# A change to a kernel

A Trainium2 kernel in raw Bass. Each change is traced through the code before it is run; then its result is given, and at the end why.

## The inputs

From the reference program:

~~~python
D_MODEL = 2048
BATCH = 1
SEQ = 256
DEPTH = 1
CHUNK = 64
Q_BLOCK = 128
HEAD_DIM = 128
FOX_HEADS = 6
FOX_W = FOX_HEADS * HEAD_DIM
DIFF_HEADS = 4
DIFF_DIM = 64
DIFF_VDIM = 2 * DIFF_DIM
DIFF_QK_W = DIFF_HEADS * 2 * DIFF_DIM
DIFF_W = DIFF_HEADS * DIFF_VDIM
SWA_HEADS = 6
SWA_KV_HEADS = 2
SWA_REP = SWA_HEADS // SWA_KV_HEADS
SWA_W = SWA_HEADS * HEAD_DIM
SWA_KV_W = SWA_KV_HEADS * HEAD_DIM
SWA_WINDOW = 128
WINDOW_CHUNKS = SWA_WINDOW // CHUNK
REL_BUCKETS = 32
REL_MAX_DIST = 128
REL_HEADS = DIFF_HEADS + SWA_HEADS
D_FF = -(-8 * D_MODEL // (3 * 256)) * 256
N_BRANCH = 3
EPS = 1e-6
NEG = -1e30
SPLIT_SIZES = [FOX_W, FOX_W, FOX_W, FOX_HEADS,
               DIFF_QK_W, DIFF_QK_W, DIFF_W,
               SWA_W, SWA_KV_W, SWA_KV_W]
IN_W = sum(SPLIT_SIZES)
SPLIT_POINTS = [int(v) for v in np.cumsum(SPLIT_SIZES)[:-1]]
kernel_name = "hybrid_gated_fox_diff_swa_block"
_drawn_inputs = setup_inputs
def setup_inputs(seed: int = 0) -> dict:
    key = jax.random.key(seed)
    ks = jax.random.split(key, 24)
    def nrm(k, shape, scale):
        return jax.random.normal(k, shape, jnp.float32) * scale
    L, D = DEPTH, D_MODEL
    return {
        "x": nrm(ks[0], (BATCH, SEQ, D), 1.0),
        "w_in": nrm(ks[1], (L, D, IN_W), D ** -0.5),
        "b_forget": 2.0 + nrm(ks[2], (L, FOX_HEADS), 0.5),
        "lambda_q1": nrm(ks[3], (L, DIFF_DIM), 0.1),
        "lambda_k1": nrm(ks[4], (L, DIFF_DIM), 0.1),
        "lambda_q2": nrm(ks[5], (L, DIFF_DIM), 0.1),
        "lambda_k2": nrm(ks[6], (L, DIFF_DIM), 0.1),
        "diff_subln_g": 1.0 + nrm(ks[7], (L, DIFF_VDIM), 0.02),
        "swa_sinks": nrm(ks[8], (L, SWA_HEADS), 0.5),
        "rel_bias_table": nrm(ks[9], (REL_BUCKETS, REL_HEADS), 0.5),
        "w_branch_fox": nrm(ks[10], (L, FOX_W, D), FOX_W ** -0.5),
        "w_branch_diff": nrm(ks[11], (L, DIFF_W, D), DIFF_W ** -0.5),
        "w_branch_swa": nrm(ks[12], (L, SWA_W, D), SWA_W ** -0.5),
        "w_gate": nrm(ks[13], (L, D, N_BRANCH * D), D ** -0.5),
        "b_gate": nrm(ks[14], (L, N_BRANCH * D), 0.02),
        "w_out": nrm(ks[15], (L, D, D), D ** -0.5),
        "norm_mix_g": 1.0 + nrm(ks[16], (L, D), 0.02),
        "norm_ffn_g": 1.0 + nrm(ks[17], (L, D), 0.02),
        "w_ffn_gate": nrm(ks[18], (L, D, D_FF), D ** -0.5),
        "w_ffn_up": nrm(ks[19], (L, D, D_FF), D ** -0.5),
        "w_ffn_down": nrm(ks[20], (L, D_FF, D), D_FF ** -0.5),
        "norm_final_g": 1.0 + nrm(ks[21], (D,), 0.02),
    }
def setup_inputs(seed=0):
    import zlib
    import numpy as np
    out = dict(_drawn_inputs(seed))
    spreads = {}
    factors = {'lambda_q1': 4.603,
     'lambda_k1': 3.342,
     'lambda_q2': 64.0,
     'diff_subln_g': 6.039,
     'swa_sinks': 64.0,
     'b_gate': 8.0,
     'norm_mix_g': 3.323,
     'norm_ffn_g': 4.182,
     'norm_final_g': 7.631}
    for name, (base, spread) in spreads.items():
        noise = np.random.default_rng([zlib.crc32(name.encode()), seed]).standard_normal(out[name].shape)
        drawn = base * np.exp(spread * noise) if base else spread * noise
        out[name] = __import__('jax').numpy.asarray(drawn.astype(out[name].dtype))
    for name, factor in factors.items():
        out[name] = (out[name] * factor).astype(out[name].dtype)
    return out
~~~

## The kernel

This version passes the check below. Parts that the changes do not touch are left out, as marked.

~~~python
from contextlib import ExitStack
import numpy as np
import concourse.bass as bass
from concourse import mybir
F32 = mybir.dt.float32
F32R = mybir.dt.float32r
ALU = mybir.AluOpType
ACT = mybir.ActivationFunctionType
AX = mybir.AxisListType
P = 128
SEQ = 256
HALVES = SEQ // P
# ... lines 13 to 18 left out
DIFF_Q = FOX_F + FOX
# ... lines 20 to 26 left out
BUCKETS, MAX_DIST = 32, 128
REL_HEADS = DIFF + SWA
RELS = 3 * P - 1
PWS = [DIFF_Q // 5] * 6 + [470] * 4
PWS += [IN_W - sum(PWS)]
PB = len(PWS)
PCOL = [sum(PWS[:b]) for b in range(PB)]
REST = IN_W - DIFF_Q
CB = 512
NCB = D // CB
BRANCHES = 3
# ... lines 38 to 44 stand in the diff
BU = KT // 2
U_GATE = PB * BU
GATE_UNITS = (BRANCHES + 1) * BU
U_OUT = U_GATE + NCB * GATE_UNITS
# ... lines 49 to 64 left out
BIAS_AT, FORGET_AT = 40, 40
class At:
    def __init__(self, i, j=None, stride=0):
        self.i, self.j, self.stride = i, j, stride
    def plus(self, k):
        return At(self.i + k, self.j, self.stride)
    def count(self, per=1, times=1, plus=0):
        base = times * (self.i // per) + plus
        return base if self.j is None else self.j * (times * self.stride // per) + base
class Lin:
    def __init__(self, base, j=None, step=0):
        self.base, self.j, self.step = base, j, step
    def plus(self, k):
        v = self.base + k
        return v if self.j is None else self.j * self.step + v
# ... lines 80 to 92 left out
def build(nc, x_d, w_in, b_forget, lq1, lk1, lq2, lk2, subln_g, sinks, rel_table, w_fox, w_diff, w_swa,
          w_gate, b_gate, w_out, mix_g, ffn_g, w_fg, w_fu, w_fd, final_g, consts, onehot, out_d):
    scratch = nc.dram_tensor("rel_rows", (REL_HEADS, RELS), F32, kind="Internal").ap()
    items = attention_items()
    with ExitStack() as ctx:
        def sb(name, shape, dt=F32, where=ctx):
            return where.enter_context(nc.sbuf_tensor(name, shape, dt))
        def sem(name):
            return ctx.enter_context(nc.semaphore(name))
        xbuf = sb("xbuf", [P, HALVES * D])
        hT_hi = sb("hT_hi", [P, KT, SEQ], F32R)
        hT_lo = sb("hT_lo", [P, KT, SEQ], F32R)
        yT_hi = sb("yT_hi", [P, KT, SEQ], F32R)
        yT_lo = sb("yT_lo", [P, KT, SEQ], F32R)
# ... lines 107 to 109 left out
        ident = sb("ident", [P, P])
        gcol = sb("gcol", [P, 2, KT])
        stat = sb("stat", [P, 320])
        with ExitStack() as early:
            proj_fox = sb("proj_fox", [P, HALVES, DIFF_Q], where=early)
            cst = sb("cst", [P, 1408], where=early)
            bt = sb("bt", [P, REL_HEADS, SEQ], where=early)
            proj_rest = sb("proj_rest", [P, HALVES, REST], where=early)
        with ExitStack() as late:
# ... lines 119 to 121 left out
            mT_hi = sb("mT_hi", [P, KT, SEQ], F32R, where=late)
            mT_lo = sb("mT_lo", [P, KT, SEQ], F32R, where=late)
# ... lines 124 to 136 left out
        def proj(h, c, n=P):
            if isinstance(c, int) and c >= DIFF_Q:
                return proj_rest[:, h, c - DIFF_Q:c - DIFF_Q + n]
            return proj_fox[:, h, bass.ds(c, n)]
        anti = cst[:, 0:128]
        neg_tri = cst[:, 128:640].rearrange("p (t q) -> p t q", t=2)
        mask_fox, mask_diff, mask_swa = (cst[:, 640 + 256 * i:896 + 256 * i] for i in range(3))
        btf = bt[:, :, :].rearrange("p h k -> p (h k)")
# ... lines 145 to 151 stand in the diff
        sc = [[xbuf[:, 1024 + 384 * (2 * i + m):1408 + 384 * (2 * i + m)] for m in range(2)] for i in range(2)]
        pT = [xbuf[:, 2560 + 384 * i:2944 + 384 * i] for i in range(2)]
        ytok = [xbuf[:, 3328 + 256 * i:3584 + 256 * i] for i in range(2)]
        junk_a = xbuf[:, 3840:3968]
# ... lines 156 to 166 left out
        ss = cols(HALVES * NCB)
        var, lnv, rst, tmp = (cols(2) for _ in range(4))
        assert used[0] <= 320
        acc = [[ctx.enter_context(nc.psum_tensor(f"acc{p}{h}", [P, CB], F32)) for h in range(HALVES)]
# ... lines 171 to 177 stand in the diff
        rows_ready, rows_stored, flipped_landed = sem("rows_ready"), sem("rows_stored"), sem("flipped_landed")
        head_landed = sem("head_landed")
        raw_landed = [sem(f"raw_landed{i}") for i in range(RAW)]
        bias_landed = [sem(f"bias_landed{b}") for b in range(BRANCHES)]
        hi_ready, lo_ready, unit_used = sem("hi_ready"), sem("lo_ready"), sem("unit_used")
        turned, turned_hi, turned_lo = sem("turned"), sem("turned_hi"), sem("turned_lo")
        proj_act, proj_dve = sem("proj_act"), sem("proj_dve")
        squared, var_ready, root_ready, rstd_ready = (sem(n) for n in ("squared", "var_ready", "root_ready", "rstd_ready"))
        vec_made, bt_turned, bt_ready = sem("vec_made"), sem("bt_turned"), sem("bt_ready")
        z_saved, gate_ready, branch_read, merge_step, m_ready = (
            sem(n) for n in ("z_saved", "gate_ready", "branch_read", "merge_step", "m_ready"))
        x_added, silu_ready, hidden_ready = (
            sem(n) for n in ("x_added", "silu_ready", "hidden_ready"))
        gained = sem("gained")
        down_done = sem("down_done")
        out_dve, out_act, out_stored, fin_landed = (
            sem(n) for n in ("out_dve", "out_act", "out_stored", "fin_landed"))
        dve_step, act_step = sem("dve_step"), sem("act_step")
        lam_dots, lam_exps, zf_ready, ez_ready, logf_ready, negc_made, negc_ready = (
            sem(n) for n in ("lam_dots", "lam_exps", "zf_ready", "ez_ready", "logf_ready", "negc_made", "negc_ready"))
        at_T, at_Tev, at_S, at_max, at_exp, at_norm, at_PT, at_PTev, at_PV, at_hi, at_lo = (
            sem(n) for n in ("at_T", "at_Tev", "at_S", "at_max", "at_exp", "at_norm", "at_PT", "at_PTev",
                             "at_PV", "at_hi", "at_lo"))
        y_squared, y_var, y_root, y_ready, y_turned = (
            sem(n) for n in ("y_squared", "y_var", "y_root", "y_ready", "y_turned"))
# ... lines 203 to 206 left out
        def _(sp):
            xv = x_d[0, :, :].rearrange("(h p) d -> p h d", p=P)
            def chunk(u, w, k, cols_, width=CB, part=None):
                slot = (u.i // 2) % RAW
                if u.i // 2 >= RAW and not (part and part[0]):
                    sp.wait_ge(lo_ready, u.count(plus=2 - 2 * RAW))
                first, tiles = part or (0, 4)
                sp.dma_start(raw[:, slot, first:first + tiles, 0:width], k_tiles(w)[:, k:k + tiles, cols_])\
                    .then_inc(raw_landed[slot], 32 * tiles // 4)
# ... lines 216 to 232 stand in the diff
                load_proj(At(6 * BU, j, BU), j * PWS[6] + PCOL[6], PWS[6])
            load_proj(At(10 * BU), PCOL[10], PWS[10])
            def load_gates(u, n, first):
                for b in range(BRANCHES):
                    for c in range(4):
                        chunk(u.plus(BU * b + 2 * c), w_gate, 4 * c, bass.ds(n * CB + b * D, CB))
                    if not first:
                        sp.wait_ge(z_saved, Lin(2 * (b + 1) - 2 * BRANCHES, n, 2 * BRANCHES).plus(0))
                    elif b == 0:
                        sp.wait_ge(at_lo, FOX)
                    bg = b_gate[0:1, bass.ds(n * CB + b * D, CB)].broadcast_to([P, CB])
                    sp.dma_start(gbias[:, b, :], bg).then_inc(bias_landed[b], 16)
                tiles = [(w, k) for w, kt in zip((w_fox, w_diff, w_swa), BRANCH_K) for k in range(0, kt, 2)]
                for c in range(4):
                    uc = u.plus(BRANCHES * BU + 2 * c)
                    (w0, k0), (w1, k1) = tiles[2 * c], tiles[2 * c + 1]
                    if w0 is w1:
                        chunk(uc, w0, k0, bass.ds(n * CB, CB))
                    else:
                        chunk(uc, w0, k0, bass.ds(n * CB, CB), part=(0, 2))
                        chunk(uc, w1, k1, bass.ds(n * CB, CB), part=(2, 2))
            load_gates(At(U_GATE), 0, True)
            sp.wait_ge(at_lo, NITEMS)
            for n in range(NCB):
                sp.dma_start(x[:, :, n * CB:(n + 1) * CB], xv[:, :, n * CB:(n + 1) * CB]).then_inc(x_again, 16)
            with sp.Fori(1, NCB) as n:
                load_gates(At(U_GATE, n, GATE_UNITS), n, False)
            with sp.Fori(0, NCB) as n:
                for c in range(4):
                    chunk(At(U_OUT + 2 * c, n, BU), w_out, 4 * c, bass.ds(n * CB, CB))
            def load_ffn(u, w, f):
                for c in range(4):
                    chunk(u.plus(2 * c), w, 4 * c, bass.ds(f * CB, CB))
            def load_down(u, f):
                for c in range(NCB):
                    slot = (u.i // 2 + c) % RAW
                    sp.wait_ge(lo_ready, u.count(plus=2 * c + 2 - 2 * RAW))
                    src = w_fd[0, bass.ds(f * CB, CB), :].rearrange("(t p) n -> p t n", p=P)
                    sp.dma_start(raw[:, slot, :, :], src[:, :, c * CB:(c + 1) * CB]).then_inc(raw_landed[slot], 32)
            load_ffn(At(U_FFN), w_fg, 0)
            load_ffn(At(U_FFN + BU), w_fu, 0)
            with sp.Fori(0, FB - 2) as j:
# ... lines 275 to 281 left out
            sp.dma_start(fin_g[:, :], final_g.rearrange("(a n) -> a n", a=1).broadcast_to([P, D]))\
                .then_inc(fin_landed, 16)
            ov = out_d[0, :, :].rearrange("(h p) d -> p h d", p=P)
            for h in range(HALVES):
                for n in range(NCB):
                    if h == 0 or n % 2 == 0:
                        sp.wait_ge(out_dve, n + 1 if h == 0 else NCB + n // 2 + 1)
                    else:
                        sp.wait_ge(out_act, n // 2 + 1)
                    sp.dma_start(ov[:, h, n * CB:(n + 1) * CB], x[:, h, n * CB:(n + 1) * CB]).then_inc(out_stored, 16)
            sp.wait_ge(out_stored, 16 * HALVES * NCB)
        @block.gpsimd
        def _(pool):
            with nc.allow_non_contiguous_dma(reason="a gain with channels on partitions"):
# ... lines 296 to 314 stand in the diff
                hi, lo = w_hi[:, u.i % RING], w_lo[:, u.i % RING]
                pe.wait_ge(hi_ready, u.count(plus=1))
                for k in range(2):
                    for h in range(HALVES):
                        for i, xs in enumerate((xh, xl)):
                            nc.tensor.matmul(acc[pair][h][:, 0:width], xs[:, kts[k], h * P:(h + 1) * P],
                                             hi[:, k, 0:width], start=first and k == 0 and i == 0, stop=False)
                pe.wait_ge(lo_ready, u.count(plus=1))
                for k in range(2):
                    for h in range(HALVES):
                        mm = nc.tensor.matmul(acc[pair][h][:, 0:width], xh[:, kts[k], h * P:(h + 1) * P],
                                              lo[:, k, 0:width], start=False, stop=last_ and k == 1)
                mm.then_inc(unit_used, 1)
            def turn(src, pair):
                for kt in range(4):
                    for h in range(HALVES):
                        at = (kt % 2) * SEQ + h * P
                        mm = nc.tensor.transpose(acc[pair][kt // 2][:, at:at + P], src[:, h, kt * P:(kt + 1) * P],
# ... lines 333 to 360 stand in the diff
                o = acc[2][1]
                nc.tensor.matmul(o[:, 0:FOX], neg_tri[:, 0, 0:P], lf[:, 0, :], start=True, stop=True)
                nc.tensor.matmul(o[:, FOX:2 * FOX], neg_tri[:, 0, P:2 * P], lf[:, 0, :], start=True, stop=False)
                nc.tensor.matmul(o[:, FOX:2 * FOX], neg_tri[:, 1, P:2 * P], lf[:, 1, :], start=False, stop=True)\
                    .then_inc(negc_made, 1)
            def scores(k, i):
# ... lines 367 to 375 left out
                nc.tensor.matmul(o[:, 0:P], t[r, 0:P], t[r, SEQ:SEQ + P], start=True, stop=not fox)
# ... lines 377 to 380 left out
                mm = nc.tensor.matmul(o[:, P:3 * P], t[r, P:2 * P], t[r, SEQ:2 * SEQ], start=True, stop=not fox)
                if fox:
                    nc.tensor.matmul(o[:, P:3 * P], l0, neg_tri[:, 0, :], start=False, stop=False)
                    mm = nc.tensor.matmul(o[:, 2 * P:3 * P], l1, neg_tri[:, 1, P:2 * P], start=False, stop=True)
                mm.then_inc(at_S, 1)
            def part_a(s):
                if 0 <= s - 3 < NITEMS and items[s - 3][0] == "diff":
# ... lines 388 to 390 left out
                    for h in range(HALVES):
                        mm = nc.tensor.transpose(acc[3][0][:, h * P:(h + 1) * P], ytok[k % 2][:, h * P:(h + 1) * P],
                                                 ident[:, :])
                    mm.then_inc(y_turned, 1)
                if s < NITEMS:
# ... lines 396 to 401 left out
                    for i, c in enumerate((qc, kc)):
                        for h in range(HALVES):
                            at = i * SEQ + h * P
                            mm = nc.tensor.transpose(acc[2][0][:, at:at + P], proj(h, c), ident[:, :])
                    mm.then_inc(at_T, 1)
                if two_maps(s - 1):
                    scores(s - 1, 1)
                if 0 <= s - 2 < NITEMS:
# ... lines 410 to 418 left out
                    if kind == "diff":
                        nc.tensor.matmul(o[:, 0:P], t[:, 0:P], v0, start=True, stop=True)
                        nc.tensor.matmul(o[:, P:2 * P], t[:, P:2 * P], v0, start=True, stop=False)
                        mm = nc.tensor.matmul(o[:, P:2 * P], t[:, 2 * P:3 * P], v1, start=False, stop=True)
                    else:
                        nc.tensor.matmul(o[:, 0:2 * P], v0, t[:, 0:2 * P], start=True, stop=False)
                        mm = nc.tensor.matmul(o[:, P:2 * P], v1, t[:, 2 * P:3 * P], start=False, stop=True)
                    mm.then_inc(at_PV, 1)
# ... lines 427 to 431 left out
            def turn_probabilities(k):
                if 0 <= k < NITEMS:
# ... lines 434 to 438 left out
                    p = sc[k % 2][0]
                    for i in range(3):
                        mm = nc.tensor.transpose(acc[3][0][:, i * P:(i + 1) * P], p[:, i * P:(i + 1) * P], ident[:, :])
                    mm.then_inc(at_PT, 1)
# ... lines 443 to 454 stand in the diff
                if u - 1 in STEP_AT:
# ... lines 456 to 462 stand in the diff
                proj_block(At(BU, j, 2 * BU), PROJ_PAIR[1], PWS[0])
                proj_block(At(2 * BU, j, 2 * BU), PROJ_PAIR[0], PWS[0])
            for b in range(5, PB):
                proj_block(At(b * BU), PROJ_PAIR[b % 2], PWS[b], attention)
            def gates(u, n, first):
                nth = Lin(0, n, 2 * BRANCHES) if not first else Lin(0)
                for b in range(BRANCHES):
                    if first and b < 2:
# ... lines 471 to 476 left out
                    for i in range(BU):
                        unit(u.plus(b * BU + i), GATE_PAIR[b], hT_hi, hT_lo, (2 * i, 2 * i + 1), i == 0, i == BU - 1)
                        if b == 0 and i == 1 and not first:
                            pe.wait_ge(m_ready, Lin(0, n, 2).plus(0))
                            pe.wait_ge(turned_lo, Lin(2 * TURN_M - 2, n, 2).plus(0))
                            turn(merged, 3)
                        if first:
                            attention(u.i + b * BU + i)
                for i, (b, k) in enumerate(BRANCH_UNITS):
                    if k == 0:
# ... lines 487 to 491 left out
                        if first:
# ... lines 493 to 498 left out
            for n in range(NCB):
# ... lines 500 to 503 left out
                for i in range(BU):
                    if n == 0 and i in (0, 6):
                        pe.wait_ge(turned_lo, 2 * TURN_X - (2 if i == 0 else 0))
# ... lines 507 to 510 left out
                    elif i == 1:
                        pe.wait_ge(x_added, HALVES * n)
                        pe.wait_ge(turned_lo, 2 * (TURN_X + n - 1))
                        turn(x[:, :, (n - 1) * CB:n * CB], 3)
            def down(u, added):
                for c, pair in enumerate((2, 1, 2, 3)):
# ... lines 517 to 527 left out
            def last_x_split(i):
                if i in (0, 6):
                    pe.wait_ge(turned_lo, 2 * TURN_A - (2 if i == 0 else 0))
# ... lines 531 to 541 left out
            with pe.Fori(0, FB - 2) as j:
# ... lines 543 to 549 left out
                pe.wait_ge(turned_lo, j * 2 + 2 * TURN_A + 2)
# ... lines 551 to 555 left out
            def turn_last_but_one(i):
                if i == 1:
                    turn_hidden(2 * (FB - 1), Lin(before))
            up_or_gate(At(U_LAST), 0, turn_last_but_one)
            up_or_gate(At(U_LAST + BU), 1)
            pe.wait_ge(turned_lo, 2 * TURN_A + 2 * (FB - 1))
            for c, pair in enumerate(LAST_DOWN_PAIR):
# ... lines 563 to 570 left out
                if c == 0:
                    turn_hidden(2 * FB, Lin(before))
            pe.wait_ge(turned_lo, 2 * TURN_A + 2 * FB)
            for h in range(HALVES):
                for c in range(NCB):
# ... lines 576 to 578 left out
                    for i in range(2):
# ... lines 580 to 583 left out
                        for k in range(2):
                            kt = 4 + 2 * i + k
                            for j, ys in enumerate((yT_hi, yT_lo)):
# ... lines 587 to 590 left out
                        for k in range(2):
                            mm = nc.tensor.matmul(o[:, :], yT_hi[:, 4 + 2 * i + k, h * P:(h + 1) * P], lo[:, k, :],
                                                  start=False, stop=i == 1 and k == 1)
                    mm.then_inc(down_done, 1)
        @block.scalar
        def _(act):
            def split(u, width=CB, halves=False):
                r = (u.i // 2) % RAW
                if halves and u.i == 0:
                    act.wait_ge(head_landed, 16)
                elif halves or u.i % 2 == 0:
                    act.wait_ge(raw_landed[r], u.count(2 * RAW, 32, 32))
                if RING <= u.i and (u.j is not None or u.i < UNITS - RING):
                    act.wait_ge(unit_used, u.count(plus=1 - RING))
                half = 2 * (u.i % 2)
                nc.scalar.activation(ring(w_hi, w_hi_end, u)[:, :, 0:width], raw[:, r, half:half + 2, 0:width], ACT.Copy)\
                    .then_inc(hi_ready, 1)
            def turn_hi(seen, pair, dst, gain=None):
                for b in range(2):
                    act.wait_ge(turned, seen.plus(b + 1))
                    if gain is None:
                        op = nc.scalar.activation(dst(2 * b, 2), acc[pair][b][:, :].rearrange("p (k t) -> p k t", k=2),
                                                  ACT.Copy)
                    else:
                        for k in range(2):
                            op = nc.scalar.activation(dst(2 * b + k, 1)[:, 0, :], acc[pair][b][:, k * SEQ:(k + 1) * SEQ],
                                                      ACT.Copy, scale=gain(2 * b + k))
                    op.then_inc(turned_hi, 1)
            def hT_at(n):
                return lambda kt, m: hT_hi[:, 4 * n + kt:4 * n + kt + m, :]
            def gain(row, n):
                return lambda kt: gcol[:, row, 4 * n + kt:4 * n + kt + 1]
# ... lines 623 to 627 left out
                                         accum_out=ss[:, h * NCB + n:h * NCB + n + 1]).then_inc(squared, 1)
            def root(k, h=slice(0, HALVES)):
                act.wait_ge(var_ready, k + 1)
                nc.scalar.activation(lnv[:, h], var[:, h], ACT.Ln).then_inc(act_step, 1)
# ... lines 632 to 650 stand in the diff
                    act.wait_ge(lam_dots, 2)
                    nc.scalar.activation(lame, lam2, ACT.Exp).then_inc(lam_exps, 1)
                    root(0)
            def proj_ticks(u, col, width, then=None, after=None):
                for i in range(BU):
                    split(u.plus(i + RING), (width, then or width)[i // 4])
# ... lines 657 to 660 left out
                nc.scalar.activation(proj(0, col, width), acc[PROJ_PAIR[(u.i // BU) % 2]][0][:, 0:width], ACT.Copy,
# ... lines 662 to 670 left out
            def exps(k, i):
# ... lines 672 to 674 left out
                for h, (a, b) in enumerate(((0, P), (P, 3 * P))):
# ... lines 676 to 681 left out
            def part_a(s):
                if 0 <= s - 3 < NITEMS and items[s - 3][0] == "diff":
                    act.wait_ge(y_turned, s - 3 - FOX + 1)
                    nc.scalar.activation(yT_hi[:, items[s - 3][5], :], acc[3][0][:, 0:SEQ], ACT.Copy,
                                         scale=sub_g).then_inc(at_hi, 1)
                if s < NITEMS:
# ... lines 688 to 694 left out
                    nc.scalar.activation(qkT[s % 2][:, 0:SEQ], acc[2][0][:, 0:SEQ], ACT.Copy, scale=scale)
                    nc.scalar.activation(qkT[s % 2][:, SEQ:], acc[2][0][:, SEQ:], ACT.Copy).then_inc(at_Tev, 1)
                if two_maps(s - 1):
                    exps(s - 1, 1)
                if 0 <= s - 2 < NITEMS:
# ... lines 700 to 708 left out
                    else:
                        nc.scalar.activation(yT_hi[:, items[k][5], :], o[:, 0:SEQ], ACT.Copy).then_inc(at_hi, 1)
# ... lines 711 to 727 left out
            def attention(u):
                if u == FORGET_AT + 1:
# ... lines 730 to 766 left out
            def ffn_ticks(u, body, first, f):
                for i in range(body):
# ... lines 769 to 779 left out
                    if i == BU - 1:
                        act.wait_ge(unit_used, u.count(plus=BU))
                        act.wait_ge(rstd_ready, 2)
                        if not first:
# ... lines 784 to 790 left out
            for i in range(FFN_UNITS):
                split(At(U_LAST + i + RING))
                if i == 2:
                    turn_hi(Lin(2 * TURN_A + 2 * (FB - 2)), 3, lambda kt, m: yT_hi[:, kt:kt + m, :])
# ... lines 795 to 801 left out
                if i == 2 * BU + 2:
                    turn_hi(Lin(2 * TURN_A + 2 * (FB - 1)), 3, lambda kt, m: yT_hi[:, 4 + kt:4 + kt + m, :])
            for i in range(RING):
                split(At(UNITS - RING + i))
# ... lines 806 to 821 left out
        def _(dve):
# ... lines 823 to 827 left out
            def split(u, width=CB):
                r = (u.i // 2) % RAW
                half = 2 * (u.i % 2)
                dve.wait_ge(hi_ready, u.count(plus=1))
                nc.vector.tensor_tensor(ring(w_lo, w_lo_end, u)[:, :, 0:width], raw[:, r, half:half + 2, 0:width],
                                        ring(w_hi, w_hi_end, u)[:, :, 0:width].bitcast(F32), ALU.subtract).then_inc(lo_ready, 1)
            def turn_lo(seen, pair, dst, hi, gain=None):
                for b in range(2):
                    dve.wait_ge(turned_hi, seen.plus(b + 1))
                    if gain is None:
                        op = nc.vector.tensor_tensor(dst(2 * b, 2), acc[pair][b][:, :].rearrange("p (k t) -> p k t", k=2),
                                                     hi(2 * b, 2).bitcast(F32), ALU.subtract)
                    else:
                        for k in range(2):
                            op = nc.vector.scalar_tensor_tensor(
                                out=dst(2 * b + k, 1)[:, 0, :], in0=acc[pair][b][:, k * SEQ:(k + 1) * SEQ],
                                scalar=gain(2 * b + k), in1=hi(2 * b + k, 1)[:, 0, :].bitcast(F32),
                                op0=ALU.mult, op1=ALU.subtract)
                    op.then_inc(turned_lo, 1)
            def at_of(t, n):
                return lambda kt, m: t[:, 4 * n + kt:4 * n + kt + m, :]
            def gain(row, n):
                return lambda kt: gcol[:, row, 4 * n + kt:4 * n + kt + 1]
# ... lines 851 to 855 left out
            def variance(k):
                dve.wait_ge(squared, HALVES * NCB * (k + 1))
                link(nc.vector.reduce_sum(tmp, ss.rearrange("p (h n) -> p h n", h=HALVES), AX.X))
                nc.vector.tensor_scalar(var, tmp, 1.0 / D, EPS, ALU.mult, ALU.add).then_inc(var_ready, 1)
# ... lines 860 to 875 stand in the diff
                    link(nc.vector.tensor_tensor(lamv[:, 2, :], lamv[:, 2, :], lamv[:, 3, :], ALU.mult))
                    nc.vector.reduce_sum(lam2[:, 0:1], lamv[:, 0, :], AX.X).then_inc(lam_dots, 1)
                    nc.vector.reduce_sum(lam2[:, 1:2], lamv[:, 2, :], AX.X).then_inc(lam_dots, 1)
                    variance(0)
                if i == 7:
                    dve.wait_ge(lam_exps, 1)
                    link(nc.vector.tensor_tensor(neglam, lame[:, 1:2], lame[:, 0:1], ALU.subtract))
                    link(nc.vector.tensor_scalar(neglam, neglam, -LAM_INIT, None, ALU.add))
                    link(nc.vector.tensor_scalar(sub_g, sub_g, 1.0 - LAM_INIT, None, ALU.mult))
                    rstd(0)
            def proj_ticks(u, col, width, then=None, after=None):
                for i in range(BU):
                    split(u.plus(i + RING), (width, then or width)[i // 4])
# ... lines 889 to 892 left out
                nc.vector.tensor_scalar(proj(1, col, width), acc[PROJ_PAIR[(u.i // BU) % 2]][1][:, 0:width],
                                        rst[:, 1:2], None, ALU.mult).then_inc(proj_dve, 1)
            def bias_masks(groups):
                for g in groups:
                    dve.wait_ge(bt_turned, g + 1)
                    mask = mask_diff if 2 * g < DIFF else mask_swa
                    nc.vector.tensor_tensor(bt[:, 2 * g:2 * g + 2, :],
                                            acc[2 + g % 4 // 2][g % 2][:, :].rearrange("p (h k) -> p h k", h=2),
                                            mask.rearrange("p (a k) -> p a k", a=1).broadcast_to([P, 2, SEQ]),
                                            ALU.add).then_inc(bt_ready, 1)
            def forget_inputs():
                dve.wait_ge(small_landed, SMALL)
# ... lines 905 to 918 left out
            def maxima(k, i):
# ... lines 920 to 924 left out
                for h, (a, b, c) in enumerate(((0, P, P), (P, 3 * P, 0))):
                    col = 2 * m + h
                    if kind == "fox":
                        op = nc.vector.scalar_tensor_tensor(
                            out=t[:, a:b], in0=o[:, a:b], scalar=negc[:, h * FOX + head:h * FOX + head + 1],
                            in1=mask_fox[:, c:SEQ], op0=ALU.add, op1=ALU.add)
                    else:
                        row = head if kind == "diff" else DIFF + head
                        start = sink_c[:, head:head + 1] if kind == "swa" else -3.0e38
                        op = nc.vector.tensor_tensor_reduce(
                            out=t[:, a:b], in0=o[:, a:b], in1=bt[:, row, c:SEQ], scale=1.0, scalar=start,
# ... lines 936 to 944 left out
            def normed(k):
# ... lines 946 to 954 left out
                if kind == "diff":
                    link(nc.vector.tensor_scalar(ylam, rinv[:, 2 * m + 2:2 * m + 4], neglam, None, ALU.mult))
                    for h, (a, b) in enumerate(((0, P), (P, 3 * P))):
                        op = nc.vector.tensor_scalar(t[1][:, a:b], t[1][:, a:b], ylam[:, h:h + 1], None, ALU.mult)
                    link(op)
                    for h, (a, b) in enumerate(((0, P), (P, 3 * P))):
# ... lines 961 to 963 left out
                else:
                    for h, (a, b) in enumerate(((0, P), (P, 3 * P))):
# ... lines 966 to 969 left out
            def part_a(s):
                if 0 <= s - 3 < NITEMS and items[s - 3][0] == "diff":
                    k = s - 3
                    dve.wait_ge(at_hi, k + 1)
                    nc.vector.scalar_tensor_tensor(out=yT_lo[:, items[k][5], :], in0=acc[3][0][:, 0:SEQ], scalar=sub_g,
# ... lines 975 to 980 left out
                if 0 <= s - 2 < NITEMS:
# ... lines 982 to 985 left out
                    else:
                        dve.wait_ge(at_hi, k + 1)
                        nc.vector.tensor_tensor(yT_lo[:, items[k][5], :], acc[3][1][:, 0:SEQ],
# ... lines 989 to 1000 left out
            def attention(u):
                if u == BIAS_AT + 1:
                    bias_masks(range(4))
                if u == BIAS_AT + 4:
                    bias_masks((4,))
                if u == FORGET_AT:
# ... lines 1007 to 1013 stand in the diff
                if u - 1 in STEP_AT:
                    part_b(STEP_AT.index(u - 1))
            proj_ticks(At(0), 0, PWS[0], after=first_block)
            dve.wait_ge(vec_made, 1)
            nc.vector.tensor_copy(rows, acc[2][0][0:REL_HEADS, 0:RELS]).then_inc(rows_ready, 1)
            with dve.Fori(0, 2) as j:
                proj_ticks(At(BU, j, 2 * BU), j * (2 * PWS[0]) + PWS[0], PWS[0])
                proj_ticks(At(2 * BU, j, 2 * BU), j * (2 * PWS[0]) + 2 * PWS[0], PWS[0])
            for b in range(5, PB):
                proj_ticks(At(b * BU), PCOL[b], PWS[b], (PWS + [CB])[b + 1], attention)
            def gate_ticks(u, n, first):
                nth = Lin(0) if first else Lin(0, n, 2 * BRANCHES)
                step4 = Lin(0) if first else Lin(0, n, 4)
                nth3 = Lin(0) if first else Lin(0, n, BRANCHES)
                for i in range(GATE_UNITS):
                    split(u.plus(i + RING))
                    if first:
                        attention(u.i + i)
                    if i == 2 and not first:
                        turn_lo(Lin(2 * TURN_M - 2, n, 2), 3, lambda kt, m: mT_lo[:, bass.ds(4 * n - 4 + kt, m), :],
                                lambda kt, m: mT_hi[:, bass.ds(4 * n - 4 + kt, m), :])
                    if i % BU == BU - 1 and i < BRANCHES * BU:
                        b = i // BU
                        dve.wait_ge(unit_used, u.count(plus=i + 1))
                        dve.wait_ge(bias_landed[b], 16 if first else n * 16 + 16)
# ... lines 1039 to 1043 left out
                    if at >= 0 and BRANCH_UNITS[at][1] + 2 == BRANCH_K[BRANCH_UNITS[at][0]]:
# ... lines 1045 to 1051 left out
                        if b:
                            for h in range(HALVES):
                                dve.wait_ge(branch_read, nth.plus(2 * b + h + 1))
                                if b == 2:
                                    dve.wait_ge(merge_step, Lin(0, step4.j, 2).plus(h + 1))
                                nc.vector.tensor_tensor(merged[:, h, :], merged[:, h, :], gate[:, b, h, :], ALU.add)\
                                    .then_inc(merge_step if b == 1 else m_ready, 1)
                dve.wait_ge(m_ready, Lin(2, step4.j, 2).plus(0))
# ... lines 1060 to 1063 left out
            for n in range(NCB):
                for i in range(BU):
                    split(At(U_OUT + n * BU + i + RING))
                    if i == 2 and n == 0:
                        turn_lo(Lin(2 * TURN_X - 2), 3, at_of(mT_lo, NCB - 1), at_of(mT_hi, NCB - 1))
                    elif i == 2:
                        turn_lo(Lin(2 * (TURN_X + n - 1)), 3, at_of(hT_lo, n - 1), at_of(hT_hi, n - 1), gain(1, n - 1))
# ... lines 1071 to 1082 left out
            def ffn_ticks(u, body, first, f):
                for i in range(body):
                    split(u.plus(i + RING))
                    if i == 2 and first:
                        turn_lo(Lin(2 * TURN_A - 2), 3, at_of(hT_lo, NCB - 1), at_of(hT_hi, NCB - 1), gain(1, NCB - 1))
                    elif i == 2:
                        turn_lo(Lin(2 * TURN_A, f, 2), 3, lambda kt, m: yT_lo[:, kt:kt + m, :],
                                lambda kt, m: yT_hi[:, kt:kt + m, :])
                    if first and i == 5:
                        variance(1)
                    if first and i == 7:
                        rstd(1)
                    if not first and BU <= i < 2 * BU and i % 2:
                        add_down(u.plus(BU), (i - BU) // 2, Lin(8, f, 8))
                    if i == body - 1:
                        dve.wait_ge(unit_used, u.count(plus=body))
                        for h in range(HALVES):
                            dve.wait_ge(silu_ready, h + 1 if first else f * 2 + 3 + h)
# ... lines 1101 to 1106 left out
            for i in range(FFN_UNITS):
                split(At(U_LAST + i + RING))
                if i == 2:
                    turn_lo(Lin(2 * TURN_A + 2 * (FB - 2)), 3, lambda kt, m: yT_lo[:, kt:kt + m, :],
# ... lines 1111 to 1118 left out
                if i == 2 * BU + 2:
                    turn_lo(Lin(2 * TURN_A + 2 * (FB - 1)), 3, lambda kt, m: yT_lo[:, 4 + kt:4 + kt + m, :],
                            lambda kt, m: yT_hi[:, 4 + kt:4 + kt + m, :])
                if i >= 2 * BU and i % 2:
                    add_down(At(U_LAST + 2 * BU), (i - 2 * BU) // 2, Lin(HALVES * NCB * (FB - 1)), LAST_DOWN_PAIR)
# ... lines 1124 to 1143 left out
            def times_gain(n):
                dve.wait_ge(x_added, HALVES * NCB * FB + NCB + n + 1)
                if n < NCB - 1:
                    dve.wait_ge(squared, HALVES * NCB * 2 + NCB + n + 1)
                    dst = x[:, 1, n * CB:(n + 1) * CB]
                else:
                    dst = hidden[:, 0, :]
                nc.vector.tensor_tensor(dst, x[:, 1, n * CB:(n + 1) * CB], fin_g[:, n * CB:(n + 1) * CB], ALU.mult)\
                    .then_inc(gained, 1)
            split(At(UNITS - 4))
            split(At(UNITS - 3))
            add_last(0, 0)
            split(At(UNITS - 2))
            split(At(UNITS - 1))
            for n in range(1, NCB):
                add_last(0, n)
            last_variance(0)
            last_rstd(0)
            dve.wait_ge(fin_landed, 16)
            for n in range(NCB):
# ... lines 1164 to 1173 stand in the diff
                dve.wait_ge(gained, n + 1)
                nc.vector.tensor_scalar(x[:, 1, n * CB:(n + 1) * CB], x[:, 1, n * CB:(n + 1) * CB], rst[:, 1:2], None,
                                        ALU.mult).then_inc(out_dve, 1)
_INS = ["x", "w_in", "b_forget", "lambda_q1", "lambda_k1", "lambda_q2", "lambda_k2", "diff_subln_g", "swa_sinks",
        "rel_bias_table", "w_branch_fox", "w_branch_diff", "w_branch_swa", "w_gate", "b_gate", "w_out",
        "norm_mix_g", "norm_ffn_g", "w_ffn_gate", "w_ffn_up", "w_ffn_down", "norm_final_g"]
def shape_constants():
    q = np.arange(P)[:, None] + P
    k = np.arange(SEQ)[None, :]
    ident = np.eye(P, dtype=np.float32)
    anti = ident[::-1]
    t = np.arange(P)[:, None]
    tri = np.concatenate([-((t + P * i) <= k).astype(np.float32) for i in range(2)], axis=1)
    fox = np.where(k <= q, 0.0, NEG)
    diff = np.where(k // CHUNK <= q // CHUNK, 0.0, NEG)
    swa = np.where((k // CHUNK <= q // CHUNK) & (k // CHUNK > q // CHUNK - 2), 0.0, NEG)
    consts = np.concatenate([ident, anti, tri, fox, diff, swa], axis=1).astype(np.float32)
    rel = np.arange(RELS) - (2 * P - 1)
    nb, exact = BUCKETS // 2, BUCKETS // 4
    n = np.abs(rel)
# ... lines 1194 to 1200 stand in the diff
    import concourse.bacc as _bacc
    from concourse import mybir as _mybir
    from concourse.bass_utils import run_bass_kernel_spmd as _run
    nc = _bacc.Bacc("TRN2", target_bir_lowering=False, num_devices=1)
    arrays, args = {}, []
    data = [(name, _np.ascontiguousarray(inputs[name])) for name in _INS]
    data += list(zip(("consts", "onehot"), shape_constants()))
# ... lines 1208 to 1210 left out
    args.append(nc.dram_tensor("out_0_dram", (1, SEQ, D), F32, kind="ExternalOutput").ap())
# ... lines 1212 to 1214 left out
~~~

## The check

Each version is built for the chip and then run in the instruction-level simulator with its race detector on. The run must end, and the outputs must be finite and agree with the reference within bounds. A version can fail by a data race, a semaphore race, a deadlock, NaN or inf, wrong values, a read of memory that it has not written, or a refusal by the build. The simulator fills memory that was never written with NaN and refuses most reads of bytes that still belong to an earlier tile. The race detector takes semaphore waits and drains, with what follows from them, as order. Queue order serves between TensorE's matmuls and transposes, except in the row-tile case below; on another engine it does not order a compute instruction's write after an earlier compute instruction's read, whatever the distance. It also counts as data races, when nothing orders them, two engines on one PSUM bank and 32-partition quadrant, reads included; two matmuls from different row tiles of one tiling mode into one bank and quadrant; and two Pool instructions in which different Q7 cores both read or both write the same 16 partitions, the cores being counted from each operand's start partition. A wait on an engine's compute instruction covers its earlier compute instructions. Most reads of SBUF or PSUM bytes last written under another tensor's name are refused, padding included.

## Change 1, to the kernel above

~~~diff
--- before.py
+++ after.py
@@ -38,7 +38,8 @@
 D_FF = 5632
 FB = D_FF // CB
 GATE_PAIR, BRANCH_PAIR = (0, 1, 0), (1, 0, 1)
-PROJ_PAIR, INPUT_PAIR = (1, 0), (1, 0, 2, 3)
+PROJ_PAIR, INPUT_PAIR = (1, 0), (2, 0, 3, 0)
+TURN_AT, SPLIT_AT = (None, 0, 2, 4), (None, None, 1, 3)
 LAST_DOWN_PAIR = (2, 0, 2, 1)
 END_PAIR = ((0, 3), (2, 1))
 KT = D // P
@@ -145,7 +146,7 @@
         oh = btf[0:BUCKETS, 0:RELS]
         rows = btf[0:REL_HEADS, 384:384 + RELS]
         tab = btf[0:BUCKETS, 768:768 + REL_HEADS]
-        gain_rows = btf[0:2 * KT, 1280:1280 + P]
+        gain_rows = [btf[0:KT, 1280 + i * P:1280 + (i + 1) * P] for i in range(2)]
         lamv = btf[:, 1024:1280].rearrange("p (a d) -> p a d", a=4)
         flipped = xbuf[:, 0:REL_HEADS * SEQ]
         qkT = [xbuf[:, 512 * i:512 * i + 512] for i in range(2)]
@@ -171,7 +172,8 @@
                for p in range(4)]
         x_landed = [sem(f"x_landed{n}") for n in range(NCB)]
         x_again = sem("x_again")
-        ident_landed = sem("ident_landed")
+        ident_landed, cst_landed = sem("ident_landed"), sem("cst_landed")
+        mix_landed, ffn_landed = sem("mix_landed"), sem("ffn_landed")
         small_landed = sem("small_landed")
         prep_landed = sem("prep_landed")
         gains_turned, gains_ready = sem("gains_turned"), sem("gains_ready")
@@ -216,17 +218,14 @@
             def load_proj(u, col, width):
                 for c in range(4):
                     chunk(u.plus(2 * c), w_in, 4 * c, bass.ds(col, width), width)
-            sp.dma_start(ident[:, :], consts[:, 0:P]).then_inc(ident_landed, 16)
             for n in range(NCB):
                 sp.dma_start(x[:, :, n * CB:(n + 1) * CB], xv[:, :, n * CB:(n + 1) * CB]).then_inc(x_landed[n], 16)
                 if n == 0:
                     for k, landed, by in ((0, head_landed, 16), (2, raw_landed[0], 32)):
                         sp.dma_start(raw[:, 0, k:k + 2, 0:PWS[0]], k_tiles(w_in)[:, k:k + 2, 0:PWS[0]])\
                             .then_inc(landed, by)
-                if n == 3:
-                    chunk(At(2), w_in, 4, bass.ds(0, PWS[0]), PWS[0])
-            for c in (2, 3):
-                chunk(At(2 * c), w_in, 4 * c, bass.ds(0, PWS[0]), PWS[0])
+                else:
+                    chunk(At(2 * n), w_in, 4 * n, bass.ds(0, PWS[0]), PWS[0])
             with sp.Fori(0, 5) as j:
                 load_proj(At(BU, j, BU), j * PWS[0] + PWS[0], PWS[0])
             with sp.Fori(0, 4) as j:
@@ -296,19 +295,19 @@
                 pool.dma_start(sub_g, subln_g[0, :].rearrange("(p a) -> p a", a=1)).then_inc(small_landed, 16)
             pool.dma_start(oh, onehot).then_inc(prep_landed, 16)
             pool.dma_start(tab, rel_table).then_inc(prep_landed, 16)
-            pool.dma_start(cst[:, :], consts[:, P:P + 1408]).then_inc(small_landed, 16)
             pool.dma_start(bforget, b_forget.broadcast_to([P, FOX])).then_inc(small_landed, 16)
             pool.dma_start(sink_c, sinks.broadcast_to([P, SWA])).then_inc(small_landed, 16)
             for i, v in enumerate((lq1, lk1, lq2, lk2)):
                 pool.dma_start(lamv[:, i, :], v.broadcast_to([P, 64])).then_inc(small_landed, 16)
+            pool.wait_ge(turned, 2 * NCB)
+            pool.dma_start(cst[:, :], consts[:, P:P + 1408]).then_inc(cst_landed, 16)
             pool.wait_ge(rows_ready, 1)
             pool.dma_start(scratch, rows).then_inc(rows_stored, 16)
             pool.wait_ge(rows_stored, 16)
-            pool.wait_ge(turned, 2 * NCB)
             pool.wait_ge(squared, HALVES * NCB)
             pool.dma_start(flipped.rearrange("p (h k) -> p h k", h=REL_HEADS),
                            bass.AP(scratch.tensor, 0, [[1, P], [RELS, REL_HEADS], [1, SEQ]])).then_inc(flipped_landed, 16)
-        SMALL = 16 * 8
+        SMALL = 16 * 7
         @block.tensor
         def _(pe):
             def unit(u, pair, xh, xl, kts, first, last_, width=CB, at_kt=None):
@@ -333,28 +332,39 @@
                                                  ident[:, :])
                     if kt % 2:
                         mm.then_inc(turned, 1)
-            pe.wait_ge(ident_landed, 48)
-            nc.tensor.transpose(acc[3][1][:, 0:2 * KT], gain_rows, ident[0:2 * KT, 0:2 * KT]).then_inc(gains_turned, 1)
-            for n in range(NCB):
+            def turn_gain(i):
+                pe.wait_ge((mix_landed, ffn_landed)[i], 16)
+                nc.tensor.transpose(acc[1][i][:, 0:KT], gain_rows[i], ident[0:KT, 0:KT])\
+                    .then_inc(gains_turned, 1)
+            def turn_input(n):
                 pe.wait_ge(x_landed[n], 16)
                 if n == 3:
-                    pe.wait_ge(gains_ready, 1)
+                    pe.wait_ge(turned_lo, 4)
                 turn(x[:, :, n * CB:(n + 1) * CB], INPUT_PAIR[n])
+            pe.wait_ge(ident_landed, 16)
+            turn_input(0)
+            turn_gain(0)
+            turn_gain(1)
             def proj_block(u, pair, width, at_unit=None, first=False):
                 if not first:
                     pe.wait_ge(hi_ready, u.count(plus=1 - RING))
                     pe.wait_ge(lo_ready, u.count(plus=1 - RING))
                 for i in range(BU):
                     if first:
-                        pe.wait_ge(turned_lo, max(i + 1, 2))
+                        if i == 0:
+                            pe.wait_ge(gains_ready, 2)
+                        pe.wait_ge(turned_lo, i + 1)
                     unit(u.plus(i), pair, hT_hi, hT_lo, (2 * i, 2 * i + 1), i == 0, i == BU - 1, width)
                     if at_unit:
                         at_unit(u.i + i)
             lf = logf.rearrange("p (t h) -> p t h", t=HALVES)
             def flip_bias(groups):
                 for g in groups:
-                    nc.tensor.matmul(acc[2 + g % 4 // 2][g % 2][:, :], anti, flipped[:, g * CB:(g + 1) * CB],
-                                     start=True, stop=True).then_inc(bt_turned, 1)
+                    for i in range(4):
+                        h, kb = 2 * g + i // 2, i % 2
+                        mm = nc.tensor.transpose(acc[2 + g % 4 // 2][g % 2][:, i * P:(i + 1) * P],
+                                                 flipped[:, h * SEQ + (1 - kb) * P:h * SEQ + (2 - kb) * P], anti)
+                    mm.then_inc(bt_turned, 1)
             def forget_sums():
                 pe.wait_ge(bt_ready, 5)
                 pe.wait_ge(logf_ready, 1)
@@ -443,12 +453,12 @@
             def attention(u):
                 if u == BIAS_AT:
                     pe.wait_ge(flipped_landed, 16)
-                    pe.wait_ge(small_landed, SMALL)
+                    pe.wait_ge(cst_landed, 16)
                     flip_bias(range(4))
                 if u == BIAS_AT + 3:
                     pe.wait_ge(bt_ready, 4)
                     flip_bias((4,))
-                if u == FORGET_AT + 5:
+                if u == FORGET_AT + 6:
                     forget_sums()
                 if u in STEP_AT:
                     part_a(STEP_AT.index(u))
@@ -456,7 +466,10 @@
                     part_b(STEP_AT.index(u - 1))
                 if u - 2 in STEP_AT and two_maps(STEP_AT.index(u - 2) - 1):
                     turn_probabilities(STEP_AT.index(u - 2) - 1)
-            proj_block(At(0), PROJ_PAIR[0], PWS[0], first=True)
+            def first_block(u):
+                if u in TURN_AT:
+                    turn_input(TURN_AT.index(u))
+            proj_block(At(0), PROJ_PAIR[0], PWS[0], first_block, first=True)
             pe.wait_ge(prep_landed, 32)
             nc.tensor.matmul(acc[2][0][0:REL_HEADS, 0:RELS], tab, oh, start=True, stop=True).then_inc(vec_made, 1)
             with pe.Fori(0, 2) as j:
@@ -632,19 +645,24 @@
                 steps[0] += 1
                 act.wait_ge(act_step, steps[0])
                 nc.scalar.activation(rst[:, h], lnv[:, h], ACT.Exp, scale=-0.5).then_inc(root_ready, 1)
-            for i, g in enumerate((mix_g, ffn_g)):
-                act.dma_start(gain_rows[i * KT:(i + 1) * KT, :], g[0, :].rearrange("(t p) -> t p", p=P))\
-                    .then_inc(ident_landed, 16)
+            act.dma_start(ident[:, :], consts[:, 0:P]).then_inc(ident_landed, 16)
+            for i, (g, landed) in enumerate(((mix_g, mix_landed), (ffn_g, ffn_landed))):
+                act.dma_start(gain_rows[i], g[0, :].rearrange("(t p) -> t p", p=P)).then_inc(landed, 16)
             act.preload_act_table_set("natural_log_exp_and_others")
             steps = [0]
             squares_to = [proj(h, IN_W - CB, CB) for h in range(HALVES)]
+            def turn_input(n):
+                turn_hi(Lin(2 * n), INPUT_PAIR[n], hT_at(n), gain(0, n))
+            split(At(0), PWS[0], halves=True)
             act.wait_ge(gains_ready, 1)
-            for n in range(NCB):
-                turn_hi(Lin(2 * n), INPUT_PAIR[n], hT_at(n), gain(0, n))
-                if n < 2:
-                    split(At(2 * n), PWS[0], halves=n == 0)
-                    split(At(2 * n + 1), PWS[0], halves=n == 0)
+            turn_input(0)
+            split(At(1), PWS[0], halves=True)
+            turn_input(1)
+            split(At(2), PWS[0])
+            split(At(3), PWS[0])
             def first_block(i):
+                if i in SPLIT_AT:
+                    turn_input(SPLIT_AT.index(i))
                 if i < NCB:
                     square(i, i)
                 if i == 6:
@@ -860,16 +878,23 @@
             def rstd(k):
                 dve.wait_ge(root_ready, k + 1)
                 newton(rst, var, tmp).then_inc(rstd_ready, 1)
-            dve.wait_ge(gains_turned, 1)
-            nc.vector.tensor_copy(gcol[:, :, :], acc[3][1][:, 0:2 * KT].rearrange("p (a t) -> p a t", a=2))\
-                .then_inc(gains_ready, 1)
-            dve.wait_ge(gains_ready, 1)
-            for n in range(NCB):
+            def save_gain(i):
+                dve.wait_ge(gains_turned, i + 1)
+                nc.vector.tensor_copy(gcol[:, i, :], acc[1][i][:, 0:KT]).then_inc(gains_ready, 1)
+            def turn_input(n):
                 turn_lo(Lin(2 * n), INPUT_PAIR[n], at_of(hT_lo, n), at_of(hT_hi, n), gain(0, n))
-                if n < 2:
-                    split(At(2 * n), PWS[0])
-                    split(At(2 * n + 1), PWS[0])
+            save_gain(0)
+            save_gain(1)
+            dve.wait_ge(gains_ready, 2)
+            turn_input(0)
+            split(At(0), PWS[0])
+            split(At(1), PWS[0])
+            turn_input(1)
+            split(At(2), PWS[0])
+            split(At(3), PWS[0])
             def first_block(i):
+                if i in SPLIT_AT:
+                    turn_input(SPLIT_AT.index(i))
                 if i == 5:
                     dve.wait_ge(small_landed, SMALL)
                     link(nc.vector.tensor_tensor(lamv[:, 0, :], lamv[:, 0, :], lamv[:, 1, :], ALU.mult))
@@ -1007,7 +1032,7 @@
                     forget_inputs()
                 if u == FORGET_AT + 2:
                     forget_logs()
-                if u == FORGET_AT + 6:
+                if u == FORGET_AT + 7:
                     forget_sums()
                 if u in STEP_AT:
                     part_a(STEP_AT.index(u))
@@ -1164,10 +1189,10 @@
                 out_first(n)
                 if n == 1:
                     add_last(1, 0)
-            times_gain(0)
             for n in range(1, NCB):
                 add_last(1, n)
-                times_gain(n)
+                times_gain(n - 1)
+            times_gain(NCB - 1)
             last_variance(1)
             last_rstd(1)
             for n in (0, 2):
@@ -1194,7 +1219,7 @@
     large = exact + np.array([int(np.float32(np.log(np.float32(max(v, 1)) / np.float32(exact)))
                                   / np.float32(np.log(MAX_DIST / exact)) * (nb - exact)) for v in n])
     bucket = np.where(rel > 0, nb, 0) + np.where(n < exact, n, np.minimum(large, nb - 1))
-    onehot = (np.arange(BUCKETS)[:, None] == bucket[None, :]).astype(np.float32)
+    onehot = (np.arange(BUCKETS)[:, None] == bucket[None, ::-1]).astype(np.float32)
     return consts, onehot
 def kernel(**inputs):
     import numpy as _np
~~~

### Trace

1. Hunks in order.
 - Pairs: `INPUT_PAIR` becomes (2, 0, 3, 0); `TURN_AT`, `SPLIT_AT` are new.
 - `gain_rows` becomes two [16,128] views, columns 1280:1536 of `btf`.
 - Semaphores `cst_landed`, `mix_landed`, `ffn_landed` are added.
 - SP: the ident load leaves; chunks 2, 4, 6 follow x blocks 1, 2, 3.
 - Pool: the `cst` load moves behind `turned` 8; `SMALL` is 112.
 - PE: gain transposes go to acc[1][0] and acc[1][1]; input turns 1..3 interleave with block 0; `flip_bias` uses transposes by `anti`; `forget_sums` is one unit later.
 - ACT and DVE preambles are interleaved the same way; DVE `forget_sums` is at +7.
 - DVE tail: `times_gain` is delayed by one block.
 - `onehot` is reversed.

2. Gain rows. `lamv` ends at column 1280, and 1536 is below 2560, so the views overlap no other early view. ACT queues ident and both rows; PE waits `ident_landed` 16 and each row's own semaphore at 16. Each transpose is [16,128] to [128,16] with `ident[0:KT, 0:KT]`, all fp32. `bt` later overwrites these columns only after `bt_turned`, which PE increments after those reads.

3. Do the gain banks collide with block 0, which accumulates in acc[1]? `save_gain(i)` waits `gains_turned` i+1 and reads acc[1][i]; while it reads bank [0], PE may write bank [1], a different bank. Unit 0 waits `gains_ready` 2, so both reads are finished first. ACT's wait for 1 covers gcol row 0, the only row its input turns use. DVE itself waits 2 before using gcol.

4. First trips. The preamble holds splits 0..3 before and after the change, and the ticks begin at RING, so RING is 4. ACT: split 0 (`head_landed`), turn 0 (`turned` 1, 2), split 1, then turn 1 waiting `turned` 3. PE: turn 0 and the gains, unit 0 needing `turned_lo` 1, `hi_ready` 1, `lo_ready` 1. DVE supplies `turned_lo` 1 and `lo_ready` 1 through turn 0 and split 0, which need `turned_hi` 1, 2 and `hi_ready` 1 from ACT's turn 0 and split 0. PE then issues turn 1, reaching `turned` 4. No cycle.

5. Middle trips. Unit 2 needs `turned_lo` 3 (turn 1) and `hi_ready` 3 (split 2). Turn 2 follows unit 2. ACT tick 1 does split(5), needing `unit_used` 2, and turn 2, needing `turned` 5 and 6: both come from PE without tick 1. Unit 4 needs `turned_lo` 5 and `hi_ready` 5 (tick 0). Turn 3 follows unit 4; ACT tick 3 needs `unit_used` 4 and `turned` 7, 8. Unit 6 waits for `turned_lo` 7 and unit 7 for 8, supplied at DVE tick 3. The chain ends. The lines of `proj_ticks` that call `after` are left out; either side of the split gives the same result here.

6. Turn 3 reuses acc[0] from turn 1. `pe.wait_ge(turned_lo, 4)` comes after DVE's turn 1 reads, each of which waited for ACT's `turned_hi`. acc[2] and acc[3] get one turn each. The rel matmul into acc[2][0] and block 1 in acc[0] come after unit 7's wait for 8. Block 2 in acc[1] waits `hi_ready` and `lo_ready` 13, whose splits come after the block 0 copies. The interleaved transposes use banks other than acc[1], so the accumulation bits of block 0 survive; the Trainium skill's PSUM page confines their clearing to the bank and quadrants written.

7. Does a square read x too early? Formerly ACT had seen `turned` 8 before the ticks. Now `square(0)` and `square(1)` follow turn 1 on ACT, and `square(2)`, `square(3)` follow turns 2 and 3, which stand first in `first_block`. Each `turned` value follows PE's wait on `x_landed[n]`. Ordered in every case.

8. `SMALL`: sub_g, bforget, sink_c and four lamv loads make 7, times 16 = 112. `cst` readers: `anti` on PE waits `cst_landed`; `neg_tri` at unit 46 is later on PE; `mask_diff` and `mask_swa` are behind `bt_turned`; `mask_fox` is added to scores PE makes later still. Pool's wait for `turned` 8 depends on nothing later from Pool: every small and prep load is already issued, and DVE tick 5 needs only those. The overwrite of x by `flipped` still follows `turned` 8 and `squared` 8.

9. Values of the flip. The old rows gave acc[q,k] = rows[127-q+k]. New rows'[j] = rows[382-j], so flipped[p,h,c] = rows[382-p-c]. The Trainium skill's TensorE page gives a transpose as in.T @ identity, so with `anti` out[q,n] = in[127-n,q]. The input starts at column (1-kb)*128, giving rows[382-127+n-(1-kb)*128-q] = rows[127-q+(128*kb+n)]. Corners: q=0, k=0 gives 127, rel -128; q=127, k=255 gives 255, rel 0. Equal to the old result. Output block i = 2*(h%2)+kb matches `"p (h k)"`. A group's `bt_turned` rides its last transpose, and TensorE completes in order. Whether the simulator honours a permutation other than identity rests on that formula.

10. Bias banks: groups 0..3 use the four banks of acc[2], acc[3]; group 4 waits `bt_ready` 4. acc[2][0] was read by the DVE copy before `rows_ready`, from which `flipped_landed` follows.

11. `forget_sums`: PE at 46 waits `bt_ready` 5 (DVE unit 44) and `logf_ready`; DVE reads at 47. Both sides moved by one. STEP_AT is left out, so its distance from the first attention step cannot be traced; no printed line contradicts the shift.

12. Tail: `times_gain(n-1)` runs after `add_last(1, n)`; its `x_added` threshold is already passed and `squared` comes from ACT after the earlier add. `gained` still counts 0..3 in order, and block 3 still goes to `hidden` last. The adds come sooner, so PE is not held longer. The ACT tail is left out.

13. Chunks 2, 4, 6 keep their slots and counts; only their place among the x loads changes.

14. No fault follows from the printed lines. The riskiest new access is turn 3 into acc[0], closed by `pe.wait_ge(turned_lo, 4)`; next is the transpose by `anti`, closed by the index identity of step 9. Remaining doubt is in STEP_AT and the simulator's treatment of a permutation. The version is expected to pass.

Verdict before the run: it passes the check (chance of passing: 82 in 100).

### Result

The version passed the check.

## Why change 1 passed

A near version failed with a data race:

~~~text
PsumBankConflict: PSUM bank conflict (core 0): PE WRITE(acc11) and the earlier DVE READ(acc11) both use PSUM bank 3, partitions 0-31, and nothing orders them: the earlier instruction is DVE instruction #1 and engine PE is only synchronized with DVE instructions through #0.
Prior Instruction I-6028 : DVE TensorCopy wait:S[gains_turned]>=1 out=[dt.float32@gcol_set:[[32, 128], [1, 16]]] in=[dt.float32@acc11_set:[[512, 128], [1, 16]]]  update:S[gains_ready]++1
[cut]
~~~

From that version to this one:

~~~diff
--- before.py
+++ after.py
@@ -335,5 +335,5 @@
             def turn_gain(i):
                 pe.wait_ge((mix_landed, ffn_landed)[i], 16)
-                nc.tensor.transpose(acc[1][1][:, i * KT:(i + 1) * KT], gain_rows[i], ident[0:KT, 0:KT])\
+                nc.tensor.transpose(acc[1][i][:, 0:KT], gain_rows[i], ident[0:KT, 0:KT])\
                     .then_inc(gains_turned, 1)
             def turn_input(n):
@@ -881,5 +881,5 @@
             def save_gain(i):
                 dve.wait_ge(gains_turned, i + 1)
-                nc.vector.tensor_copy(gcol[:, i, :], acc[1][1][:, i * KT:(i + 1) * KT]).then_inc(gains_ready, 1)
+                nc.vector.tensor_copy(gcol[:, i, :], acc[1][i][:, 0:KT]).then_inc(gains_ready, 1)
             def turn_input(n):
                 turn_lo(Lin(2 * n), INPUT_PAIR[n], at_of(hT_lo, n), at_of(hT_hi, n), gain(0, n))
~~~

The weakest place is the pair of gain transposes. PE issues `turn_gain(0)` and `turn_gain(1)` with no wait on DVE between them, while `save_gain(0)` may start at `gains_turned` 1. `nc.tensor.transpose(acc[1][i][:, 0:KT], ...)` keeps this right: PE writes acc[1][1] while DVE reads acc[1][0], a different bank. The next PE write to either bank is unit 0, and it stands behind `pe.wait_ge(gains_ready, 2)`, so both copies are complete.

The near version put both results in acc[1][1], in disjoint columns `i * KT:(i + 1) * KT`. Its message names a DVE TensorCopy from acc11 that waits for `gains_turned` 1, against a PE write to acc11 in bank 3, ordered only up to DVE #0. The PE instruction is cut; it is likely the transpose of `turn_gain(1)`, since unit 0's matmuls come after the wait for 2.

The deciding rule is in the check's text, the message and the Trainium skill's PSUM page: two engines must be kept apart by bank and 32-partition quadrant, so disjoint columns do not help. That page reports the collision as a hardware error on trn2; neither version was run on a chip.

The trace in hindsight. The forecast was right. Step 3 decided it: it asked whether the gain banks collide, separated acc[1][0] from acc[1][1], and closed the later writes with `gains_ready` 2. Step 14 ranked turn 3 into acc[0] as riskiest; the near run failed at the banks of step 3. The pass settles two doubts for the simulator: the transpose by `anti` gives the values derived in step 9, and the shift of `forget_sums` by one unit is tolerated. Step 11 rested on the left-out `STEP_AT`, step 5 on the left-out call of `after`, and step 12 partly on the unprinted ACT tail.

To carry over. When one batched transpose is split so that another engine may read the first result while TensorE writes the second, check that the results lie in different PSUM banks or quadrants, or that a wait separates them; disjoint columns of one bank are not enough.
